# A change to a kernel

A Trainium2 kernel in raw Bass. Each change is traced through the code before it is run; then its result is given, and at the end why.

## The inputs

From the reference program:

~~~python
D_MODEL = 1024
BATCH = 1
SEQ = 512
DEPTH = 2
HEAD_DIM = 64
N_HEADS_SB = 4
N_HEADS_FOX = 4
DIL_PATTERNS = ((128, 1), (512, 4), (2048, 16))
N_HEADS_PER_DIL = 4
N_HEADS_DIL = N_HEADS_PER_DIL * len(DIL_PATTERNS)
N_HEADS_MEM = 4
N_MEM = 256
N_BRANCH = 4
Q_BLOCK = 128
ROPE_THETA = 10000.0
EPS = 1e-6
NEG_BIG = -1e4
W_SB = N_HEADS_SB * HEAD_DIM
W_FOX = N_HEADS_FOX * HEAD_DIM
W_DILQKV = N_HEADS_DIL * HEAD_DIM
W_DIL = N_HEADS_PER_DIL * HEAD_DIM
W_MEM = N_HEADS_MEM * HEAD_DIM
IN_SPLITS = (W_SB,) * 4 + (W_FOX,) * 4 + (N_HEADS_FOX,) + (W_DILQKV,) * 3 + (W_DIL, W_MEM, W_MEM, N_BRANCH * D_MODEL)
D_IN = 4 * W_SB + 4 * W_FOX + N_HEADS_FOX + 3 * W_DILQKV + W_DIL + 2 * W_MEM + N_BRANCH * D_MODEL
kernel_name = 'hybrid_sb_fox_dilated_mem_gated'
F32 = jnp.float32
_drawn_inputs = setup_inputs
def setup_inputs(seed: int = 0) -> dict:
    key = jax.random.key(seed)
    ks = jax.random.split(key, 13)
    def nrm(k, shape, fan_in):
        return jax.random.normal(k, shape, F32) * fan_in ** -0.5
    return {
        'x': jax.random.normal(ks[0], (BATCH, SEQ, D_MODEL), F32),
        'mem': jax.random.normal(ks[1], (BATCH, N_MEM, D_MODEL), F32),
        'ln_gain': 1.0 + 0.02 * jax.random.normal(ks[2], (DEPTH, D_MODEL), F32),
        'mem_ln_gain': 1.0 + 0.02 * jax.random.normal(ks[3], (DEPTH, D_MODEL), F32),
        'qk_gain': 1.0 + 0.02 * jax.random.normal(ks[4], (DEPTH, 6, HEAD_DIM), F32),
        'w_in': nrm(ks[5], (DEPTH, D_MODEL, D_IN), D_MODEL),
        'b_forget': jax.random.uniform(ks[6], (DEPTH, N_HEADS_FOX), F32, 2.0, 6.0),
        'w_mem_kv': nrm(ks[7], (DEPTH, D_MODEL, 2 * W_MEM), D_MODEL),
        'w_br_sb': nrm(ks[8], (DEPTH, W_SB, D_MODEL), W_SB),
        'w_br_fox': nrm(ks[9], (DEPTH, W_FOX, D_MODEL), W_FOX),
        'w_br_dil': nrm(ks[10], (DEPTH, W_DIL, D_MODEL), W_DIL),
        'w_br_mem': nrm(ks[11], (DEPTH, W_MEM, D_MODEL), W_MEM),
        'w_out': nrm(ks[12], (DEPTH, D_MODEL, D_MODEL), D_MODEL),
    }
def setup_inputs(seed=0):
    import zlib
    import numpy as np
    out = dict(_drawn_inputs(seed))
    spreads = {}
    factors = {'ln_gain': 5.208, 'mem_ln_gain': 8.0, 'qk_gain': 8.0}
    for name, (base, spread) in spreads.items():
        noise = np.random.default_rng([zlib.crc32(name.encode()), seed]).standard_normal(out[name].shape)
        drawn = base * np.exp(spread * noise) if base else spread * noise
        out[name] = __import__('jax').numpy.asarray(drawn.astype(out[name].dtype))
    for name, factor in factors.items():
        out[name] = (out[name] * factor).astype(out[name].dtype)
    return out
~~~

## The kernel

This version passes the check below. Parts that the changes do not touch are left out, as marked.

~~~python
from contextlib import ExitStack
import concourse.bass as bass
import numpy as np
from concourse import mybir
P = 128
D = 1024
S = 512
MEM = 256
DEPTH = 2
KT = D // P
HALF = KT // 2
TT = S // P
HD = 64
NH = 4
NG = 3
STRIDE = 4
ROPE_THETA = 10000.0
EPS = 1e-6
NEG = -1e30
EXP_CAP = 1e19
F_LOW = 32
BY_CLASS = 64
RAW_SLOTS = 4
SPLIT_SLOTS = 4
EARLY = SPLIT_SLOTS - 1
P_SLOTS = 3
ROOM_AT_END = 4
ROOM = 5
CONST_LOADS = 3 + 2 * DEPTH
F32 = mybir.dt.float32
F32R = mybir.dt.float32r
ALU = mybir.AluOpType
ACT = mybir.ActivationFunctionType
AX = mybir.AxisListType
DIL, SB, MM, FOX = "dil", "sb", "mem", "fox"
BRANCHES = (DIL, SB, MM, FOX)
W = NH * HD
COLS = {
    SB: dict(q=0, k=W, v=2 * W, z=3 * W),
    FOX: dict(q=4 * W, k=5 * W, v=6 * W, z=7 * W, f=8 * W),
    DIL: dict(q=8 * W + NH, k=11 * W + NH, v=14 * W + NH, z=17 * W + NH),
    MM: dict(q=18 * W + NH, z=19 * W + NH),
}
GATE0 = 20 * W + NH
D_IN = GATE0 + 4 * D
GATE_ORDER = {SB: 0, FOX: 1, DIL: 2, MM: 3}
GAIN = {(FOX, "q"): 0, (FOX, "k"): 1, (DIL, "q"): 2, (DIL, "k"): 3, (MM, "q"): 4, (MM, "k"): 5}
OUT_BANK = (0, 1, 2, 0)
DIL_CHUNKS = 4
BLOCKS = {MM: (((0, 0, 2), (1, 2 * P, 2)), ((2, 0, 2), (3, 2 * P, 2))),
          FOX: (((3, 0, 4),), ((2, 0, 3), (0, 3 * P, 1)), ((1, 0, 2),))}
class Tile:
    def __init__(self, kind, branch, idx):
        self.kind, self.branch, self.idx = kind, branch, idx
        self.items = []
        self.n = 0
        self.width = MEM if kind in ("mk", "mv") else S
    @property
    def normed(self):
        return self.kind == "mk" or (self.kind in "qk" and self.branch != SB)
    @property
    def rope(self):
        return self.kind in "qk" and self.branch == DIL
    @property
    def raw(self):
        return self.kind not in ("g", "y", "o")
    @property
    def of_h(self):
        return self.kind not in ("mk", "mv", "y", "o")
def plan_layer():
    steps, tiles, stream = [], [], []
    def add(kind, *args):
        steps.append((kind, *args))
    def source(t):
        if t.kind in ("mk", "mv"):
            return [("kv", h, (t.idx + 2 * (t.kind == "mv")) * P) for h in range(2)]
        if t.kind == "g":
            return [("in", h, GATE0 + GATE_ORDER[t.branch] * D + t.idx * P) for h in range(2)]
        if t.kind == "y":
            return [(t.branch, 0, t.idx * P)]
        if t.kind == "o":
            return [("out", h, t.idx * P) for h in range(2)]
        return [("in", h, COLS[t.branch][t.kind] + t.idx * P) for h in range(2)]
    def source_tiles(item):
        return 2 if stream[item][0] in BRANCHES else HALF
    def new(kind, branch=None, idx=0):
        t = Tile(kind, branch, idx)
        t.n = len(tiles)
        for s in source(t):
            t.items.append(len(stream))
            stream.append(s)
        tiles.append(t)
        return t
    def row_scores(p):
        return [[("row", DIL, 2 * p + e, c + i) for i in range(2) for e in range(2)] for c in range(0, DIL_CHUNKS, 2)]
    def room():
        return [("room",)]
    def stick_breaking():
        order = [(p, j) for p in range(2) for j in reversed(range(TT))]
        def both(kind, s):
            return [(kind, *order[s], e) for e in range(2)]
        split = []
        for s in range(len(order) + 2):
            if s < len(order):
                yield both("sb_z", s) + both("sb_soft", s)
            if s == 0:
                yield room()
            if s >= 2:
                if s == len(order) + 1:
                    yield from [room()] * 2
                yield both("sb_pv", s - 2) + ([("pair", SB, order[s - 2][0])] if order[s - 2][1] == 0 else [])
                if order[s - 2][1] == 0:
                    split = [("og", SB, order[s - 2][0])]
            if 1 <= s <= len(order):
                yield from ([step] for step in both("sb_sum", s - 1))
            if s < len(order):
                yield both("sb_plus", s)
                yield split + room()
                split = []
                yield from [room()] * (TT - 1 - order[s][1])
        yield split
    def dilated():
        b = DIL
        order = [(p, c) for p in range(2) for c in range(DIL_CHUNKS)]
        later = []
        for s in range(len(order) + 1):
            if s < len(order):
                p, c = order[s]
                yield [("col", b, 2 * p + e, c) for e in range(2)]
            for e in range(2):
                for _ in range(min(2, len(later))):
                    yield [later.pop(0)]
                if s >= 1:
                    p, c = order[s - 1]
                    h = 2 * p + e
                    yield [("pv", b, h, c)]
                    if c == DIL_CHUNKS - 1:
                        yield [("fin", b, h)]
                        later += [("inv", b, h), ("fin2", b, h)]
                        if e:
                            later += [("pair", b, p), ("og", b, p)]
        yield from ([step] for step in later)
    def by_rows():
        order = [(b, p, i) for b in (MM, FOX) for p in range(2) for i in range(len(BLOCKS[b]))]
        def both(kind, s):
            return [(kind, *order[s], e) for e in range(2)]
        split = []
        for s in range(len(order) + 1):
            yield (both("rs", s) if s < len(order) else []) + (both("rt", s - 1) if s else [])
            if s:
                b, p, i = order[s - 1]
                last = i == len(BLOCKS[b]) - 1
                yield both("rv", s - 1) + split + ([("pair", b, p)] if last else [])
                split = [("og", b, p)] if last else []
            if s < len(order):
                yield both("rd", s)
        yield split
    waiting = {2: [], 3: [], 4: [], 5: []}
    def dense(group, others=(), lag=1):
        others = list(others)
        weight = sum(map(len, others))
        places = sum(source_tiles(n) for t in group for n in t.items)
        done = given = 0
        order = [(t, h, i) for t in group for h, item in enumerate(t.items) for i in range(source_tiles(item))]
        for t, h, i in order:
            item = t.items[h]
            if i == 0:
                add("split", item + SPLIT_SLOTS - 1)
            add("mm", t, h, i)
            done += 1
            while given * places < weight * done:
                unit = others.pop(0)
                steps.extend(unit)
                given += len(unit)
            if i < source_tiles(item) - 1:
                continue
            if h == 0:
                if waiting[2] and waiting[2][-1].normed:
                    add("low", waiting[2][-1])
                for r in waiting[5]:
                    add("post5", r)
                waiting[5] = []
                while waiting[2] and len(waiting[2]) >= max(lag, 1 + waiting[2][0].normed) and not (waiting[3] and waiting[3][-1].rope and waiting[2][0].rope):
                    waiting[3].append(waiting[2].pop(0))
                    add("post2", waiting[3][-1])
            if h == len(t.items) - 1:
                add("post1", t)
                for r in waiting[3]:
                    add("post3", r)
                for r in waiting[4]:
                    add("post4", r)
                waiting[5] = waiting[4]
                waiting[4] = [r for r in waiting[3] if r.rope]
                waiting[3] = []
                waiting[2].append(t)
    def pair_of(kind, b):
        return [new(kind, b, i) for i in range(2)]
    def named(*names):
        return [new(kind, MM if kind[0] == "m" else DIL, i) for kind, i in names]
    dense(named(("q", 0), ("k", 0), ("q", 2), ("k", 2), ("q", 4), ("k", 4), ("q", 1), ("k", 1)),
          [room(), [("x_sum",)]] + [room()] * 6 + [[("mem_square",)]] + [room()] * 2 + [[("mem_scale",)]] + [room()], lag=2)
    dense(named(("v", 0), ("q", 3), ("k", 3), ("v", 2), ("q", 5), ("k", 5), ("v", 4)),
          [room()] + [[("mem_t", c)] + ([("mem_low", c - 1)] if c else []) for c in range(4)] + [[("mem_low", 3)]]
          + [room()] * 2 + row_scores(0), lag=2)
    dense(named(("v", 1), ("mk", 0), ("v", 3), ("mk", 1), ("v", 5), ("z", 0), ("mv", 0), ("z", 1), ("mv", 1)),
          [room()] * 8 + row_scores(1) + [room()] * ROOM + [[("max", DIL)]], lag=2)
    dense([new("f", FOX)] + pair_of("q", SB) + pair_of("k", SB) + pair_of("v", SB) + pair_of("z", SB)
          + pair_of("z", MM) + pair_of("q", MM) + pair_of("k", FOX),
          [room(), *dilated(), *stick_breaking()] + [room()] * ROOM_AT_END)
    dense(pair_of("q", FOX) + pair_of("v", FOX) + pair_of("z", FOX) + [new("g", DIL, dt) for dt in range(KT)],
          [room(), *by_rows()])
    for dt in range(KT):
        dense([new("g", SB, dt)] + ([new("y", FOX, dt - 1)] if dt else []))
        dense([new("g", MM, dt), new("y", DIL, dt), new("y", SB, dt)])
        dense([new("g", FOX, dt), new("y", MM, dt)])
    dense([new("y", FOX, KT - 1)])
    dense([new("o", None, dt) for dt in range(HALF + 1)])
    add("out", 0)
    dense([new("o", None, dt) for dt in range(HALF + 1, KT - 1)])
    dense([new("o", None, KT - 1)], [room(), [("out", 1)]])
    add("out", 2)
    assert all(t.kind == "o" for t in waiting[2]) and not any(waiting[i] for i in (3, 4, 5))
    return steps, tiles, stream
class Signal:
    now = 0
    def __init__(self, sem, keys):
        self.sem = sem
        self.n = {k: i + 1 for i, k in enumerate(keys)}
        assert len(self.n) == len(keys)
    def of(self, key, ago=0):
        return self.sem, self.n[key] + (Signal.now - ago) * len(self.n)
    def before(self, key):
        n = self.of(key)[1] - 1
        return (self.sem, n) if n else None
class Ring:
    def __init__(self, n, users):
        self.n, self.users = n, users
        self.at = {u[0]: i for i, u in enumerate(users)}
    def slot(self, user):
        return (self.at[user] + Signal.now * len(self.users)) % self.n
    def before(self, user):
        i = self.at[user] - self.n
        if i >= 0:
            return self.users[i][1].of(self.users[i][2])
        return self.users[i][1].of(self.users[i][2], ago=1) if Signal.now else None
def constants():
    i = np.arange(P)
    k, q = i[:, None], i[None, :]
    pack = [
        k == q,
        np.ones((P, P)),
        k // HD == q // HD,
        k >= q,
        k < q,
        NEG * (k > q), NEG * (k >= q), NEG * (k < q), NEG * ((q > k) | ((q - k) % STRIDE != 0)),
        NEG * ((k > q) | ((q - k) % STRIDE != 0)),
    ]
    square = np.stack([np.broadcast_to(a, (P, P)).astype(np.float32) for a in pack], 1)
    pick = np.eye(NH, dtype=np.float32)
    inv = np.float32(ROPE_THETA) ** (-np.arange(HD // 2, dtype=np.float32) / np.float32(HD // 2))
    ang = inv.astype(np.float32)[:, None] * np.arange(S, dtype=np.float32)[None]
    cos, sin = np.cos(ang), np.sin(ang)
    rope = np.stack([np.concatenate([cos, cos] * 2), np.concatenate([-sin, sin] * 2)], 1)
    return dict(square=square, pick=pick, rope=rope.astype(np.float32))
IDENT, ONES, HEADSUM, LATER, EARLIER, M_CAUSAL, M_STRICT, M_BAND, M_COMB_T, M_COMB = range(10)
def build(nc, x_in, mem_in_dram, ln_gain, mem_ln_gain, qk_gain, w_in, b_forget, w_mem_kv, w_br, w_out,
          c_square, c_pick, c_rope, out):
    steps, tiles, stream = plan_layer()
    n_items = len(stream)
    all_items = DEPTH * n_items
    of_kind = lambda kind: [s[1:] for s in steps if s[0] == kind]
    x_dram = nc.dram_tensor("x_scratch", (P, KT * S), F32, kind="Internal").ap()
    ctx = ExitStack()
    with ctx:
        def sb(name, shape, dt=F32):
            return ctx.enter_context(nc.sbuf_tensor(name, shape, dt))
        def bank(name):
            return ctx.enter_context(nc.psum_tensor(name, [P, 512], F32))
        def sem(name):
            return ctx.enter_context(nc.semaphore(name))
# ... lines 281 to 320 left out
        mem_lo = [sq_lo[:, :, :].rearrange("p a s -> p (a s)"), sk_lo[:, :, :].rearrange("p a s -> p (a s)")]
        q_of = {DIL: (dq_hi, dq_lo), SB: (sq_hi, sq_lo), FOX: (sq_hi, sq_lo), MM: (dq_hi, dq_lo)}
        k_first = {DIL: 0, SB: 0, FOX: 4, MM: 0}
        k_of = {DIL: (dk_hi, dk_lo), SB: (sk_hi, sk_lo), FOX: (dk_hi, dk_lo), MM: (mk_hi, mk_lo)}
        keep_hi, keep_lo = dk_hi, dk_lo
        og = {
            DIL: ([og_dil_hi[:, a, :] for a in range(2)], [og_dil_lo[:, a, :] for a in range(2)]),
            SB: ([dq_hi[:, 2 + a, :] for a in range(2)], [dq_lo[:, 2 + a, :] for a in range(2)]),
            MM: ([dq_hi[:, 4 + a, :] for a in range(2)], [dq_lo[:, 4 + a, :] for a in range(2)]),
            FOX: ([dk_hi[:, 2 + a, :] for a in range(2)], [dk_lo[:, 2 + a, :] for a in range(2)]),
        }
        m_hi = [dk_hi[:, i, :] for i in (0, 1, 4, 5)] + [t[:, i, :] for t in (dq_hi, sq_hi) for i in (0, 1)]
# ... lines 333 to 352 left out
        T = bank("turn")
        R = [bank("score0"), bank("score1")]
# ... lines 355 to 374 left out
        def signal(name, keys):
            return Signal(sem(name), list(keys))
        def posts(i, test):
            return [s[1].n for s in steps if s[0] == f"post{i}" and test(s[1])]
        def last_y(t):
            return (t.kind, t.branch, t.idx) == ("y", FOX, KT - 1)
        def plain(t):
            return t.branch == SB and t.kind in ("q", "k")
        tile_at = {(t.kind, t.branch, t.idx): t.n for t in tiles}
        normed_tiles = [t.n for t in tiles if t.normed]
# ... lines 385 to 415 left out
        qk_hi_ready = signal("qk_hi_ready", [s[1].n for s in steps if (s[0] == "post1" and plain(s[1]))
                                             or (s[0] in ("post3", "post5") and s[1].normed and s[1].rope == (s[0] == "post5"))])
        qk_lo_ready = signal("qk_lo_ready", [s[1].n for s in steps if (s[0] == "post2" and plain(s[1]))
                                             or (s[0] in ("post3", "post5") and s[1].normed and s[1].rope == (s[0] == "post5"))])
        v_turned = signal("v_turned", v_tiles)
        v_ready = signal("v_ready", v_tiles)
# ... lines 422 to 438 left out
        max_kept = signal("max_kept", [DIL])
        max_ready = signal("max_ready", [b for (b,) in of_kind("max")])
        max_natural = signal("max_natural", [DIL])
        col_done = signal("col_done", of_kind("col"))
        p_ready = signal("p_ready", of_kind("col"))
        s_masked = signal("s_masked", of_kind("col"))
        rs_done = signal("rs_done", of_kind("rs"))
        rs_max = signal("rs_max", of_kind("rs"))
# ... lines 447 to 451 left out
        rv_done = signal("rv_done", of_kind("rv"))
        pv_done = signal("pv_done", of_kind("pv"))
        den_ln = signal("den_ln", of_kind("fin"))
        den_ready = signal("den_ready", of_kind("fin"))
        o_ready = signal("o_ready", of_kind("fin2"))
        pair_gated = signal("pair_gated", of_kind("pair"))
        og_hi_ready = signal("og_hi_ready", of_kind("pair"))
        og_lo_ready = signal("og_lo_ready", of_kind("pair"))
        sbk = of_kind("sb_z")
        z_done = signal("z_done", sbk)
# ... lines 462 to 472 left out
        def bank_taken(t):
            if t.raw:
                return (f_raw, "sum") if t.kind == "f" else (raw_ready, t.n)
            return {"g": (g_kept, t.n), "y": (y_gated, t.n), "o": (x_new, t.idx)}[t.kind]
        def raw_through(t):
            if t.kind == "z":
                return z_ready, t.n
            if t.kind == "f":
                return f_sum, "softplus"
            if t.n in v_turned.n:
                return v_turned, t.n
            return (normed_ready, t.n) if t.normed else (qk_lo_ready, t.n)
        dense_ring = Ring(2, [(t.n, *bank_taken(t)) for t in tiles])
        raw_ring = Ring(2, [(t.n, *raw_through(t)) for t in tiles if t.raw])
        sig_ring = Ring(2, [(t.n, z_ready, t.n) if t.kind == "z" else (t.n, y_gated, tile_at["y", t.branch, t.idx])
                            for t in tiles if t.kind == "z" or (t.kind == "g" and t.branch != DIL)])
        square_ring = Ring(2, [(t.n, normed_ready, t.n) if t.normed else (t.n, f_sum, "softplus")
                               for t in tiles if t.normed or t.kind == "f"])
        normed_users, turned_users = [[], []], [[], []]
        for s in steps:
# ... lines 493 to 497 left out
            elif s[0] == "post2" and s[1].kind == "f":
                normed_users[0].append((s[1].n, f_sum, "scan"))
                turned_users[0].append((s[1].n, f_low, 0))
            elif s == ("max", DIL):
                normed_users[0].append(("max", max_ready, DIL))
            elif s[0] == "x_sum":
                turned_users[0].append(("x_sum", x_total, 0))
        normed_ring, turned_ring = [Ring(1, u) for u in normed_users], [Ring(1, u) for u in turned_users]
        gated_ring = Ring(2, [(n, y_added, n) for n in y_added.n] + [(tile_at["y", FOX, KT - 1], last_m, "sum")])
        def in_out_bank(s):
            return s[0] == "row" and s[3] % 2 == 1
        turn_users, score_users, probs_users, turned_probs_users = [], [], [], []
        out_users = [[], [], []]
        in_other_bank = set([t.n for t in tiles if t.n in head_summed.n or t.n in v_turned.n
                             if t.branch == DIL or t.kind in ("mk", "mv")][1::2])
        for s in steps:
            if s[0] == "x_sum":
# ... lines 515 to 517 left out
            elif s[0] == "post2" and s[1].n in v_turned.n:
                (out_users[2] if s[1].n in in_other_bank else turn_users).append((s[1].n, v_ready, s[1].n))
            elif s == ("max", DIL):
                turn_users.append((("max", DIL, 0), max_kept, DIL))
                out_users[2].append((("max", DIL, 1), max_ready, DIL))
            elif s[0] == "mem_t":
                score_users.append((s, mem_lo_ready, s[1]))
            elif s[0] == "row":
                (out_users[s[2] % 2] if in_out_bank(s) else score_users).append((s, row_max, s[1:]))
            elif s[0] == "col":
                score_users.append((s, s_masked, s[1:]))
                probs_users.append((s[1:], pv_done, s[1:]))
            elif s[0] == "sb_z":
                score_users.append((s, z_kept, s[1:]))
            elif s[0] == "sb_sum":
                probs_users.append((s[1:], sb_pv_done, s[1:]))
                if s[2] == TT - 1:
                    out_users[1 + s[3]].append(((SB, s[1]), log_a, (s[1], 0, s[3])))
            elif s[0] == "rs":
                score_users.append((s, rs_exp, s[1:]))
# ... lines 538 to 543 left out
            if s[0] == "sb_pv" and s[2:] == (TT - 1, 0):
                out_users[0].append(((SB, s[1]), pair_gated, (SB, s[1])))
            if s[0] == "pv" and s[3] == 0:
                b, h = s[1], s[2]
                out_users[OUT_BANK[h]].append(((b, h), o_ready, (b, h)))
# ... lines 549 to 553 left out
        def wait(eng, what):
            if what:
                eng.wait_ge(*what)
        def rows_of(h):
            return slice(h % 2 * HD, h % 2 * HD + HD)
        def den_rows(h):
            return rows_of(h + 1)
        def flat(ap):
            return ap.rearrange("p a s -> p (a s)")
        def item_width(g):
            return (2 if stream[g % n_items][0] in BRANCHES else HALF) * P
        def global_item(n):
            return Signal.now * n_items + n
        def turn_place(t):
            return A1 if t.n in in_other_bank else T
        def score_bank(s):
            return (O, A0)[s[2] % 2] if in_out_bank(s) else R[score_ring.slot(s)]
        def score_free(s):
            return (out_ring[s[2] % 2] if in_out_bank(s) else score_ring).before(s)
        def turn_place_free(t):
            return (out_ring[2] if t.n in in_other_bank else turn_ring).before(t.n)
        def rope_place(t):
            return rope_tiles.index(t.n) % 2 if t.rope else 0
        def normed_place(t):
            return normed_of[rope_place(t)]
        def square_parts(t):
            i = square_ring.slot(t.n)
            if t.rope or t.kind == "mk":
                return [part[:, i, 0:t.width] for part in (og_dil_hi, og_dil_lo)]
            if t.kind == "q" and t.branch == FOX:
                return [part[:, t.idx, :] for part in (sq_hi, sq_lo)]
            return [part[:, 4 + i, :] for part in (dq_hi, dq_lo)]
        def cosine_place(t):
            return probs[:, 1 + rope_place(t), :]
        def turned_place(t):
            return turned_of[rope_place(t)]
        def halves_there(t):
            i = rope_tiles.index(t.n)
            return halves_in[i % 2], 64 * (Signal.now * len(rope_tiles) // 2 + i // 2 + 1)
        def token_stage(i):
            return (flat(raw[:, :, :]), flat(sig[:, :, :]), mem_tok[:, 0, :], mem_tok[:, 1, :])[i]
        def x_square_place(kt):
            return sig[:, kt % 2, :] if kt else turned[:, :]
        def turn_bank(i, a):
            return (R[a], (O, A0)[a])[i % 2]
        def sb_width(j):
            return S - j * P
        def sig_place(t):
            return sig_dil[:, t.idx, :] if (t.kind, t.branch) == ("g", DIL) else sig[:, sig_ring.slot(t.n), :]
        def qk_place(t):
            if t.kind == "mk":
                return mk_hi[:, t.idx, :], mk_lo[:, t.idx, :]
            hi, lo = (q_of if t.kind == "q" else k_of)[t.branch]
            i = t.idx + (k_first[t.branch] if t.kind == "k" else 0)
            return hi[:, i, :], lo[:, i, :]
        def in_order(t, kept, src):
            if t.branch == DIL and t.idx >= 2:
                return kept.rearrange("p (r u) -> p r u", r=STRIDE), src.rearrange("p (u r) -> p r u", r=STRIDE)
            return kept, src
        @block.sync
        def _(sp):
            def load_item(g):
                layer, n = divmod(g, n_items)
                name, half, col = stream[n]
                if name in BRANCHES:
                    src = w_br[name][layer, :, :, col:col + P]
                    dst = w_raw[:, g % RAW_SLOTS, 0:2 * P].rearrange("p (k c) -> p k c", k=2)
                else:
                    full = {"in": w_in, "kv": w_mem_kv, "out": w_out}[name]
                    src = full[layer, :, half * HALF:(half + 1) * HALF, col:col + P]
                    dst = w_raw[:, g % RAW_SLOTS, :].rearrange("p (k c) -> p k c", k=HALF)
                sp.dma_start(dst, src).then_inc(w_in_sem[g % RAW_SLOTS], 16)
# ... lines 626 to 648 left out
            for l in range(DEPTH):
                Signal.now = l
                for s in steps:
# ... lines 652 to 659 left out
                    if s[0] != "split":
                        continue
                    g = global_item(s[1])
                    if g + RAW_SLOTS < all_items:
# ... lines 664 to 666 left out
                    if s[1] == EARLY:
                        if l:
                            sp.wait_ge(*pair_gated.of(of_kind("pair")[-1], ago=1))
                        else:
                            sp.wait_ge(x_placed, 2 * TT)
# ... lines 672 to 694 left out
        def _(pe):
            def mm(o, lhsT, rhs, start=False, stop=False):
                return nc.tensor.matmul(o, lhsT, rhs, start=start, stop=stop, skip_group_check=True)
            def three(o, wh, wl, xh, xl, start, stop):
                mm(o, wh, xh, start=start)
                mm(o, wh, xl)
                return mm(o, wl, xh, stop=stop)
            def three_twice(both, start):
                for part in range(3):
                    for o, wh, wl, xh, xl in both:
                        mm(o, wl if part == 2 else wh, xl if part == 1 else xh, start=start and part == 0)
            def out_bank(i):
                return (R[0], R[1], O, A0)[i]
# ... lines 708 to 718 left out
            def once(what):
                sem_, n = what
                if seen.get(sem_.num, 0) < n:
                    seen[sem_.num] = n
                    pe.wait_ge(sem_, n)
            for l in range(DEPTH):
                Signal.now = l
                def operand(t, kt):
# ... lines 727 to 730 left out
                    if t.kind == "y":
                        once(og_lo_ready.of((t.branch, kt)))
                        return og[t.branch][0][kt], og[t.branch][1][kt]
                    if t.kind == "o":
                        once(last_m.of("lo") if kt == KT - 1 else m_lo_ready.of(kt))
# ... lines 736 to 742 left out
                def qk_there(kind, branch, idx):
                    once(qk_lo_ready.of(tile_at[kind, branch, idx]))
# ... lines 745 to 757 left out
                for s in steps:
# ... lines 759 to 770 left out
                    elif kind == "out":
                        if l < DEPTH - 1:
                            continue
                        a = min(s[1], 1)
                        for i in range(TT):
                            if s[1] == 1:
# ... lines 777 to 781 left out
                            if s[1] != 1:
                                last.then_inc(out_turned, 1)
                    elif kind == "mem_t":
                        c = s[1]
                        once((setup, 5))
# ... lines 787 to 793 left out
                    elif kind == "mm":
                        t, half, i = s[1:]
                        if (l, t.n) == (0, 0):
                            if (half, i) == (0, 0):
                                first_tile()
                            continue
                        g = global_item(t.items[half])
                        o = dense_bank[dense_ring.slot(t.n)][:, 0:t.width]
# ... lines 802 to 808 left out
                        wl = w_lo[:, g % SPLIT_SLOTS, i * P:(i + 1) * P]
                        start, stop = half == 0 and i == 0, half == len(t.items) - 1 and i == parts - 1
                        if t.kind == "f":
                            mm(o, wh, xh, start=start)
# ... lines 813 to 838 left out
                    elif kind == "row":
                        once((setup_pool, 5))
                        b, h, last_c = s[1:]
                        pair = h // 2
                        if h % 2 == 0 or last_c % 2 == 0:
                            continue
                        for c in (last_c - 1, last_c):
                            heads = [("row", b, h_, c) for h_ in (h - 1, h)]
                            for s_ in heads:
                                wait(pe, score_free(s_))
                            both = [(s_[2], rows_of(s_[2]), score_bank(s_)) for s_ in heads]
                            if c < 2:
                                qk_there("q", b, pair)
                                qk_there("k", b, pair)
                                for n, (qt, at) in enumerate((((1, 0), (2, 2 * P)), ((3, 0), (0, 2 * P)))[c]):
                                    first = max(qt - 1, 0)
                                    width = (qt - first + 1) * P
                                    for h_, r_, bank_ in both:
# ... lines 857 to 873 left out
                    elif kind == "max":
                        b = s[1]
                        pe.wait_ge(*row_max.of((b, NH - 1, DIL_CHUNKS - 1)))
                        for order in range(2):
                            wait(pe, (turn_ring, out_ring[2])[order].before(("max", b, order)))
                            for i in range(TT):
                                last = nc.tensor.transpose((T, A1)[order][0:NH, i * P:(i + 1) * P], negmax[:, order, i, :], ident)
# ... lines 881 to 893 left out
                        def products(at, width, tile, keys, queries):
                            key_tile = tile + k_first[b]
                            three_twice([(o_[:, at:at + width], kh[r_, key_tile, keys], kl[r_, key_tile, keys],
                                          qh[r_, tile, queries], ql[r_, tile, queries]) for h_, r_, o_ in both], at == 0)
                        def less_maximum(h_, o, row, stop=False):
                            return mm(o, pick[:, h_:h_ + 1].to_broadcast((P, P)), row, stop=stop)
# ... lines 900 to 926 left out
                        def values(v, i, tile):
                            once(v_ready.of(tile))
                            return (v[:, i, pair, 0:2, :] if h % 2 == 0 else v[:, i, pair, 1:3, :])\
                                .rearrange("p s c -> p (s c)")
# ... lines 931 to 1012 left out
                    elif kind == "sb_sum":
                        p, j, e = key = s[1:]
                        n = sb_n[key] % 4
                        if j == TT - 1:
                            wait(pe, out_ring[1 + e].before((SB, p)))
                        pe.wait_ge(*plus_lo.of(key))
                        a = (A0, A1)[e][:, j * P:S]
                        mm(a, rc(LATER), keep_hi[:, n, 0:sb_width(j)], start=j == TT - 1)
                        mm(a, rc(LATER), keep_lo[:, n, 0:sb_width(j)], stop=j == 0).then_inc(sum_done.sem, 1)
                    elif kind == "sb_pv":
# ... lines 1023 to 1031 left out
                        if j == TT - 1:
                            wait(pe, out_ring[0].before((SB, p)))
                        once(v_ready.of(tile_at["v", SB, p]))
                        for e_ in range(2):
# ... lines 1036 to 1039 left out
        def _(act):
            def first_split(j):
                act.wait_ge(w_in_sem[j], 16)
                act.activation(w_hi[:, j, :], w_raw[:, j, :], ACT.Copy).then_inc(w_hi_ready, 1)
            def first_square(i):
                act.wait_ge(x_tok_in[i], 16)
                if i:
                    act.wait_ge(first_squares, i)
                act.activation(flat(square[:, :, :]), token_stage(i), ACT.Square, accum_out=first_ms[:, i:i + 1])\
                    .then_inc(first_squares, 1)
            def first_high(u):
                act.wait_ge(x_placed, 4 * u + 4)
                c = slice(u * MEM, (u + 1) * MEM)
                for kt in range(KT):
                    act.activation(h_hi[:, kt, c], xT[:, kt, c], ACT.Copy, scale=ln_all[:, kt:kt + 1]).then_inc(first_h_hi, 1)
# ... lines 1055 to 1066 left out
            for l in range(DEPTH):
                Signal.now = l
                def log_exp(t):
                    act.wait_ge(*sig_capped.of(t.n))
                    act.activation(sig_place(t), sig_place(t), ACT.Ln).then_inc(sig_ln.sem, 1)
                    act.wait_ge(*sig_ln.of(t.n))
                    act.activation(sig_place(t), sig_place(t), ACT.Exp, scale=-1.0).then_inc(sig_ready.sem, 1)
                for s in steps:
# ... lines 1075 to 1217 left out
                    elif kind == "inv":
                        b, h = s[1:]
                        act.wait_ge(*pv_done.of((b, h, DIL_CHUNKS - 1)))
                        den = (O, A0, A1)[OUT_BANK[h]][den_rows(h), :]
                        wait(act, o_ready.before((b, h)))
                        inv = inv_den[rows_of(h), :]
                        act.activation(inv, den, ACT.Ln).then_inc(den_ln.sem, 1)
                        act.wait_ge(*den_ln.of((b, h)))
                        act.activation(inv, inv, ACT.Exp, scale=-1.0).then_inc(den_ready.sem, 1)
                    elif kind == "og":
                        key = s[1:]
                        act.wait_ge(*pair_gated.of(key))
                        act.activation(og[key[0]][0][key[1]], o_norm[:, :], ACT.Copy).then_inc(og_hi_ready.sem, 1)
                    elif kind == "sb_soft":
                        key = s[1:]
# ... lines 1233 to 1256 left out
        def _(dve):
            dve.memset(eps, EPS).then_inc(setup, 1)
            dve.memset(one, 1.0).then_inc(setup, 1)
            def x_place(i):
                for a in range(2):
                    dve.wait_ge(x_turned, 2 * i + a + 1)
                    dve.tensor_copy(xT[:, 4 * a:4 * a + 4, i * P:(i + 1) * P],
                                    turn_bank(i, a)[:, :].rearrange("p (k s) -> p k s", k=4)).then_inc(x_placed, 1)
            def first_low(u, kt):
                c = slice(u * MEM, (u + 1) * MEM)
                dve.wait_ge(first_h_hi, u * KT + kt + 1)
                dve.scalar_tensor_tensor(out=h_lo[:, kt, c], in0=xT[:, kt, c], scalar=ln_all[:, kt:kt + 1],
                                         in1=f(h_hi[:, kt, c]), op0=ALU.mult, op1=ALU.subtract).then_inc(first_h_lo[u], 1)
# ... lines 1270 to 1282 left out
            def h_low(kt, layer):
                dve.wait_ge(*h_hi_ready.of(kt))
                dve.scalar_tensor_tensor(out=h_lo[:, kt, :], in0=xT[:, kt, :],
                                         scalar=ln_all[:, layer * KT + kt:layer * KT + kt + 1],
                                         in1=f(h_hi[:, kt, :]), op0=ALU.mult, op1=ALU.subtract).then_inc(h_lo_ready.sem, 1)
            def add_squares(kt):
                dve.wait_ge(*x_squares.of(kt))
                if kt >= 2:
                    dve.wait_ge(*x_summed.of(kt - 1))
                dve.tensor_tensor(turned[:, :], turned[:, :], x_square_place(kt), ALU.add).then_inc(x_summed.sem, 1)
            def constants_in_place():
                dve.wait_ge(const_in, 16 * CONST_LOADS)
                dve.wait_ge(setup_pool, 5)
                stage = flat(probs[:, :, :])
                for l in range(DEPTH):
                    last = dve.tensor_scalar(qk_g[:, 6 * l:6 * l + 6:2], qk_g[:, 6 * l:6 * l + 6:2], HD ** -0.5, None, ALU.mult)
                last.then_inc(setup, 1)
                dve.tensor_copy(rconst[:, :, :].rearrange("p a b -> p (a b)"), stage[:, 0:9 * P]).then_inc(setup, 1)
                dve.tensor_copy(pick[F_LOW:F_LOW + NH, 0:NH], stage[0:NH, 9 * P:9 * P + NH])
                dve.tensor_copy(pick[BY_CLASS:BY_CLASS + NH, NH:2 * NH], stage[0:NH, 9 * P:9 * P + NH])
                dve.tensor_copy(pick[0:NH, 0:NH], stage[0:NH, 9 * P:9 * P + NH]).then_inc(setup, 1)
                dve.wait_ge(setup, 5)
            constants_in_place()
            for l in range(DEPTH):
                Signal.now = l
                def cap(t):
                    dve.wait_ge(*sig_exp.of(t.n))
                    dve.tensor_scalar(sig_place(t), sig_place(t), EXP_CAP, 1.0, ALU.min, ALU.add)\
                        .then_inc(sig_capped.sem, 1)
                for s in steps:
# ... lines 1313 to 1330 left out
                    elif kind == "post1":
# ... lines 1332 to 1361 left out
                        elif t.kind == "y" and t.branch == DIL:
# ... lines 1363 to 1365 left out
                            else:
                                dve.wait_ge(*og_lo_ready.of((FOX, 1)))
                                dve.wait_ge(*rv_done.of((FOX, 1, len(BLOCKS[FOX]) - 1, 1)))
                            dve.tensor_tensor(acc[t.idx % 2][:, :], bank_[:, :], sig_dil[:, t.idx, :], ALU.mult)\
                                .then_inc(y_gated.sem, 1)
# ... lines 1371 to 1435 left out
                    elif kind == "post2" and s[1].kind == "f":
# ... lines 1437 to 1439 left out
                        wait(dve, turned_ring[0].before(s[1].n))
                        dve.tensor_scalar(normed[0:NH, :], v, -1.0, 0.0, ALU.mult, ALU.max).then_inc(f_sum.sem, 1)
                        dve.wait_ge(*f_act.of("ln"))
                        dve.wait_ge(*f_sum.of("relu"))
# ... lines 1444 to 1458 left out
                        def masked(out_, a, mask):
                            part = by_tile[:, a:a + mask.shape[1], :]
                            return dve.tensor_tensor_reduce(out=part, in0=part, in1=mask, scale=-1.0, scalar=-NEG, op0=ALU.add,
                                                            op1=ALU.min, accum_out=out_)
# ... lines 1463 to 1472 left out
                    elif kind == "max":
                        b = s[1]
                        if l:
                            dve.wait_ge(*col_done.of(of_kind("col")[-1], ago=1))
                        dve.wait_ge(*max_turned.of((b, 0)))
                        wait(dve, normed_ring[0].before("max"))
                        dve.tensor_copy(normed[0:NH, :], T[0:NH, :]).then_inc(max_kept.sem, 1)
                        dve.wait_ge(*max_kept.of(DIL))
                        dve.wait_ge(*max_turned.of((b, 1)))
                        natural = lambda ap: ap.rearrange("p (u r) -> p r u", r=STRIDE)
                        dve.tensor_tensor(natural(negmax_r[0:NH, :]), A1[0:NH, :].rearrange("p (r u) -> p r u", r=STRIDE),
                                          natural(normed[0:NH, :]), ALU.min).then_inc(max_natural.sem, 1)
                        dve.wait_ge(*max_natural.of(DIL))
                        dve.tensor_copy(negmax_r[BY_CLASS:BY_CLASS + NH, :].rearrange("p (r u) -> p r u", r=STRIDE),
# ... lines 1487 to 1493 left out
                        def masked(blocks, mask):
                            return dve.tensor_tensor(to[:, blocks, :], bank_[:, blocks, :], mask, ALU.add)
# ... lines 1496 to 1544 left out
                    elif kind == "pair":
# ... lines 1546 to 1548 left out
                        if b != DIL:
                            wait(dve, og_lo_ready.before(key))
                            dve.wait_ge(*(sb_pv_done.of((p, 0, 1)) if b == SB else rv_done.of((b, p, len(BLOCKS[b]) - 1, 1))))
                            dve.tensor_tensor(o_norm[:, :], O[:, :], z, ALU.mult).then_inc(pair_gated.sem, 1)
                        else:
# ... lines 1554 to 1595 left out
            def low(g):
                pool.wait_ge(w_hi_ready, g + 1)
                if g % n_items in f_items:
                    by_tile = lambda ap: ap.rearrange("p (k c) -> p k c", c=P)
                    high, whole = by_tile(w_hi[:, g % SPLIT_SLOTS, :]), by_tile(w_raw[:, g % RAW_SLOTS, :])
                    pool.tensor_tensor(high[:, :, F_LOW:F_LOW + NH], whole[:, :, 0:NH], f(high[:, :, 0:NH]), ALU.subtract)\
                        .then_inc(w_lo_ready, 1)
                    return
                c = slice(0, item_width(g))
                pool.tensor_tensor(w_lo[:, g % SPLIT_SLOTS, c], w_raw[:, g % RAW_SLOTS, c],
                                   f(w_hi[:, g % SPLIT_SLOTS, c]), ALU.subtract).then_inc(w_lo_ready, 1)
# ... lines 1607 to 1666 left out
def kernel(x, mem, ln_gain, mem_ln_gain, qk_gain, w_in, b_forget, w_mem_kv,
# ... lines 1668 to 1670 left out
    def features_down(g):
        return np.asarray(g).reshape(DEPTH, KT, P).transpose(0, 2, 1)
# ... lines 1673 to 1684 left out
    ap = {k[3:]: nc.dram_tensor(k, v.shape, mybir.dt.from_np(v.dtype), kind="ExternalInput").ap()
          for k, v in arrays.items()}
    result = nc.dram_tensor("result", (S, D), F32, kind="ExternalOutput").ap()
    def rows_split(w):
        return w.rearrange("l (k p) c -> l p k c", p=P)
# ... lines 1690 to 1697 left out
~~~

## The check

Each version is built for the chip and then run in the instruction-level simulator with its race detector on. The run must end, and the outputs must be finite and agree with the reference within bounds. A version can fail by a data race, a semaphore race, a deadlock, NaN or inf, wrong values, a read of memory that it has not written, or a refusal by the build. The simulator fills memory that was never written with NaN and refuses most reads of bytes that still belong to an earlier tile.

## Change 1, to the kernel above

~~~diff
--- before.py
+++ after.py
@@ -124,21 +124,25 @@
         order = [(p, c) for p in range(2) for c in range(DIL_CHUNKS)]
         later = []
         for s in range(len(order) + 1):
+            unit = []
             if s < len(order):
                 p, c = order[s]
-                yield [("col", b, 2 * p + e, c) for e in range(2)]
+                unit += [("col", b, 2 * p + e, c) for e in range(2)]
             for e in range(2):
-                for _ in range(min(2, len(later))):
+                for _ in range(min(2, len(later)) if e else 0):
                     yield [later.pop(0)]
                 if s >= 1:
                     p, c = order[s - 1]
                     h = 2 * p + e
-                    yield [("pv", b, h, c)]
-                    if c == DIL_CHUNKS - 1:
-                        yield [("fin", b, h)]
-                        later += [("inv", b, h), ("fin2", b, h)]
-                        if e:
-                            later += [("pair", b, p), ("og", b, p)]
+                    unit.append(("pv", b, h, c))
+                yield unit
+                unit = []
+                if s == 0 or c < DIL_CHUNKS - 1:
+                    continue
+                yield [("fin", b, h)]
+                later += [("inv", b, h), ("room",), ("fin2", b, h)]
+                if e:
+                    later += [("pair", b, p), ("og", b, p)]
         yield from ([step] for step in later)
     def by_rows():
         order = [(b, p, i) for b in (MM, FOX) for p in range(2) for i in range(len(BLOCKS[b]))]
@@ -147,13 +151,13 @@
         split = []
         for s in range(len(order) + 1):
             yield (both("rs", s) if s < len(order) else []) + (both("rt", s - 1) if s else [])
+            if s < len(order):
+                yield both("rd", s)
             if s:
                 b, p, i = order[s - 1]
                 last = i == len(BLOCKS[b]) - 1
                 yield both("rv", s - 1) + split + ([("pair", b, p)] if last else [])
                 split = [("og", b, p)] if last else []
-            if s < len(order):
-                yield both("rd", s)
         yield split
     waiting = {2: [], 3: [], 4: [], 5: []}
     def dense(group, others=(), lag=1):
@@ -200,15 +204,16 @@
     dense(named(("q", 0), ("k", 0), ("q", 2), ("k", 2), ("q", 4), ("k", 4), ("q", 1), ("k", 1)),
           [room(), [("x_sum",)]] + [room()] * 6 + [[("mem_square",)]] + [room()] * 2 + [[("mem_scale",)]] + [room()], lag=2)
     dense(named(("v", 0), ("q", 3), ("k", 3), ("v", 2), ("q", 5), ("k", 5), ("v", 4)),
-          [room()] + [[("mem_t", c)] + ([("mem_low", c - 1)] if c else []) for c in range(4)] + [[("mem_low", 3)]]
-          + [room()] * 2 + row_scores(0), lag=2)
+          [room()] * 2 + [unit for c in range(4) for unit in
+                          ([("mem_t", c)] + ([("mem_low", c - 1)] if c else []), room())] + [[("mem_low", 3)], room()], lag=2)
     dense(named(("v", 1), ("mk", 0), ("v", 3), ("mk", 1), ("v", 5), ("z", 0), ("mv", 0), ("z", 1), ("mv", 1)),
-          [room()] * 8 + row_scores(1) + [room()] * ROOM + [[("max", DIL)]], lag=2)
-    dense([new("f", FOX)] + pair_of("q", SB) + pair_of("k", SB) + pair_of("v", SB) + pair_of("z", SB)
+          [room()] * 2 + row_scores(0) + [room()] * 6 + row_scores(1) + [room()] * 3 + [[("max", DIL)]] + [room()] * 4, lag=2)
+    q, k, v = pair_of("q", SB), pair_of("k", SB), pair_of("v", SB)
+    dense([q[0], k[0], v[0], q[1], k[1], v[1], new("f", FOX)] + pair_of("z", SB)
           + pair_of("z", MM) + pair_of("q", MM) + pair_of("k", FOX),
-          [room(), *dilated(), *stick_breaking()] + [room()] * ROOM_AT_END)
+          [*dilated(), *stick_breaking()] + [room()] * ROOM_AT_END)
     dense(pair_of("q", FOX) + pair_of("v", FOX) + pair_of("z", FOX) + [new("g", DIL, dt) for dt in range(KT)],
-          [room(), *by_rows()])
+          [room(), *by_rows()], lag=2)
     for dt in range(KT):
         dense([new("g", SB, dt)] + ([new("y", FOX, dt - 1)] if dt else []))
         dense([new("g", MM, dt), new("y", DIL, dt), new("y", SB, dt)])
~~~

### Trace

1. Hunks in order.
   - `dilated()`: `col` and the first `pv` share one unit, pops from `later` happen only at `e == 1`, and `("room",)` sits between `inv` and `fin2`. It touches `score_ring`, `out_ring` and `inv_den`.
   - `by_rows()`: `rd` comes before `rv`.
   - `dense` calls: `row_scores(0)` moves to the third group, and `mem_t` units are spaced by rooms.
   - Fourth `dense` call: SB tiles are created by `q, k, v = pair_of("q", SB), pair_of("k", SB), pair_of("v", SB)` but listed as `[q[0], k[0], v[0], q[1], k[1], v[1], new("f", FOX)]`. It touches tile numbers, `t.items`, weight stream positions, split slots and `w_hi_ready`/`w_lo_ready`.
   - Fifth `dense` call: `room()` dropped, `lag=2`.

2. `dilated()` by hand. At s=0 the unit is two `col`s, yielded at e=0. At e=1 the unit is empty, and an empty unit only extends `steps` by nothing. At s=4, `order[3]` is p=0, c=3: `pv` h0, `fin` h0, then `later` = inv0, room, fin2_0. At e=1 inv0 and room are popped, then `pv` h1 and `fin` h1. At s=5, e=0 emits the `col`s and `pv` h2. At e=1 fin2_0 and inv1 are popped, then `pv` h3.
   Can h3 meet bank 0 while h0 is still there? `OUT_BANK = (0, 1, 2, 0)` gives both bank 0, and h3's ring predecessor carries `o_ready` of h0, from fin2_0. That step precedes `pv` h3, so no cycle arises here. The variable `c` at the `continue` test is bound by `p, c = order[s - 1]` whenever s >= 1, so the test reads the intended chunk.

3. Tail of the first pair: s=6 pops room and fin2_1, s=7 pops `pair` and `og`. h2's `fin` is emitted at s=8, so its `inv` follows fin2_1. `wait(act, o_ready.before((b, h)))` covers `inv_den`. Nothing inverts.

4. Moved `row` and `mem_t` steps. Ring users are rebuilt from `steps`, so a changed order changes the rings with it. `mem_low 3` ends the second group's others, and `mk` is a tile of the third group, so the memory halves still come first in program order. `row_scores(0)` needs q0, k0, q2 and similar tiles from group one. These precede it.

5. `by_rows` with `rd` earlier: `rd` of s needs `rs` of s, which stands in the unit before. The bodies of `rs`, `rd`, `rt`, `rv` are left out, so only the emission order can be judged, and that has each producer ahead.

6. Now the fourth group. `new` appends to the stream at creation: `t.items.append(len(stream))`. With B as the first new item, creation order gives q0 = B, B+1; q1 = B+2, B+3; k0 = B+4, B+5; k1 = B+6, B+7; v0 = B+8, B+9; v1 = B+10, B+11; f = B+12, B+13.
   The group walks q0, k0, v0, q1, k1, v1, f. The matmul order of items is therefore B, B+1, B+4, B+5, B+8, B+9, B+2, B+3, B+6, and so on. In every other group, creation order and listing order coincide.

7. Do the dense banks survive this? `dense_ring` is indexed by tile number: with q0 = a, k0 = a+2 waits for q0 and v0 = a+4 for k0; q1 = a+1 waits for a-1; f = a+6 for v0. Each predecessor is walked earlier, so the ring's order holds. The weights are the next question.

8. `add("split", item + SPLIT_SLOTS - 1)` is emitted when the item's first matmul is. Entering the group, splits up to B+2 are issued. The sequence then is:
   - at B: split B+3
   - at B+1: split B+4
   - at B+4: split B+7
   - at B+5: split B+8
   - at B+8: split B+11
   - at B+9: split B+12
   - at B+2: split B+5
   - at B+3: split B+6

   The matmuls of B+5 (second half of k0) need the split of B+5. That step comes after all of k0's and v0's steps.

9. Could PE reach B+5 anyway? Its operand is `w_lo[:, g % SPLIT_SLOTS, ...]`, filled by Pool's `low(g)`, which ends `.then_inc(w_lo_ready, 1)`. The PE wait lines are left out. `low` opens `pool.wait_ge(w_hi_ready, g + 1)`, a cumulative count over items: it assumes splits come in stream order. For g = B+7 it needs B+8 increments. Up to B+4 there have been B+5; split B+7 gives B+6, B+8 gives B+7, and only B+11 gives B+8. So Pool stops at `low(B+7)` until ACT has split B+8 and B+11.

10. What lets ACT go on? Slot of B+7 equals slot of B+3, since they differ by 4. B+3 belongs to q1's second half and is unread until q0, k0 and v0 are done. ACT's reuse wait is left out, but there are two possibilities. If it waits for PE to have passed B+3, by count or by item, PE has passed at most B, B+1 and B+4, which is three items against four.
    PE cannot pass B+5: a cumulative `w_lo_ready` wait for B+6 is one short with Pool stopped, and the true data come from split B+5, queued behind split B+7 on ACT. ACT waits for PE, PE for Pool and ACT, Pool for ACT: a closed cycle.

11. Alternative: if the reuse wait were absent, ACT's split of B+7 would overwrite B+3's `w_hi` before q1 reads it. That would be a race or wrong values. The passing version reuses four slots over hundreds of items, so some reuse wait must be in the left-out ACT lines; the cycle is the likely course.

12. Does the load queue rescue it? `load_item(g + RAW_SLOTS)` follows each split in the same step order. Within a raw slot the order stays 3, 7, 11 and 4, 8, 12 relative to B, so the raw data would arrive for B+7. Raw availability does not release ACT's split slot or Pool's count. An early raw load breaks no link.

13. Fifth group, briefly: `lag=2` delays `post2`; all its tiles are made in listing order, so its stream is monotone. f now stands after v1; its scan is used by FOX rows of the fifth group, which come later. No fault is found.

14. Weighing: the reordered SB tiles leave the weight stream in creation order while the split pipeline looks ahead by stream position with cumulative counts. The stop occurs in layer 0, when k0's second half is reached, on every schedule, before any output. A hang ranks first; an overwritten split slot with wrong values or a race ranks next, should the unseen reuse wait be weaker than supposed.

Verdict before the run: it deadlocks (chance of passing: 4 in 100).

### Result

The version deadlocked.

~~~text
DeadlockException: Deadlock detected!
simulate(): machine quiescent with 43 timeline(s) still parked — deadlock:
  core 0 I-11934: parked on SemWait { wait: SyncWait { sync_type: semaphore, id: 128, ant_name: Some("w_used"), wait_mode: sem_ge_imm, wait_value: Some(54), wait_reg: None }, receive_overhead_ns: 11 }
  core 0 I-14398: parked on SemWait { wait: SyncWait { sync_type: semaphore, id: 128, ant_name: Some("w_used"), wait_mode: sem_ge_imm, wait_value: Some(52), wait_reg: None }, receive_overhead_ns: 8 }
  core 0 I-2244: parked on SemWait { wait: SyncWait { sync_type: semaphore, id: 127, ant_name: Some("w_lo_ready"), wait_mode: sem_ge_imm, wait_value: Some(54), wait_reg: None }, receive_overhead_ns: 29 }
~~~

## Trying a fix

Steps 6 to 10 found this fault. Three earlier groups hold 24 tiles, so B is 48: PE's `w_lo_ready` wait for 54 is item B+5, and 52 on `w_used` fits B+3 before B+7, with only 51 passed. The message names no owner for 54 on `w_used`. Creation must follow listing.

~~~diff
--- before.py
+++ after.py
@@ -209,6 +209,5 @@
     dense(named(("v", 1), ("mk", 0), ("v", 3), ("mk", 1), ("v", 5), ("z", 0), ("mv", 0), ("z", 1), ("mv", 1)),
           [room()] * 2 + row_scores(0) + [room()] * 6 + row_scores(1) + [room()] * 3 + [[("max", DIL)]] + [room()] * 4, lag=2)
-    q, k, v = pair_of("q", SB), pair_of("k", SB), pair_of("v", SB)
-    dense([q[0], k[0], v[0], q[1], k[1], v[1], new("f", FOX)] + pair_of("z", SB)
+    dense([new(kind, SB, i) for i in range(2) for kind in "qkv"] + [new("f", FOX)] + pair_of("z", SB)
           + pair_of("z", MM) + pair_of("q", MM) + pair_of("k", FOX),
           [*dilated(), *stick_breaking()] + [room()] * ROOM_AT_END)
~~~

The comprehension creates q0, k0, v0, q1, k1, v1 and then f, so items B to B+13 are multiplied in stream order and every split looks exactly three items ahead. The cumulative counts then fit. Tile numbers follow the walk too, which suits the rings indexed by them. The risk is a second fault that the hang hid: the later f tile, `lag=2` in the fifth group, or `rd` before `rv`, whose bodies are left out. Chance of passing: 66 in 100.

The patched version passed the check.

The passing run bears out that creation order was the fault: the patch cures it and keeps the new walking order and every other hunk, none of which was tested alone. The patched version was not run on a chip. The printed groups show no other place to mend. That 51 items had passed, and that the wait for 52 guards B+7, are guesses at left-out lines. The message names no owner for that wait or for the one on `w_lo_ready`; that PE makes the latter is inferred, since PE's wait lines are left out.

## Why change 1 failed

The rule comes from the code's cumulative counts: prefetch, split slots and waits such as `pool.wait_ge(w_hi_ready, g + 1)` all go by position in `stream`, so items must be created in the order in which `dense` walks them. Before the change each tile was created in its place in the group's list, which kept the two orders equal. The same waits would hang a chip; the Trainium skill's page on debugging hangs lists unsatisfiable semaphore waits as a cause.

The trace in hindsight. The verdict was right, and steps 8 to 10 decided it. The split sequence, the slot arithmetic and Pool's count of B+8 against B+5 recount correctly. One detail is false: step 1 says that the fifth `dense` call drops `room()`, but the diff drops it from the fourth call, and the fifth keeps `[room(), *by_rows()]` and gains only `lag=2`. Step 4 also says that `mem_low` 3 ends the second group's others, where a `room()` follows it. The verdict rested on neither. Step 10 rested on an unseen reuse wait; the parks on `w_used` make such a wait likely, and the deadlock settles the alternative of step 11. Step 5 judged only emission order because the bodies are left out, and step 7 relied on `raw_ready`, whose key order is not printed. The patched version passed with the hunk of step 5 unchanged, but it replaces the tile order that step 7 judged, so its pass does not test step 7.

To carry over. When a change reorders tiles in a list but creates them elsewhere, compare creation order with walking order wherever prefetch and slot reuse count by stream position, and run the counts for the first out-of-order item.
